# A change to a kernel

A Trainium2 kernel in Tile. Each change is traced through the code before it is run; then its result is given, and at the end why.

## The inputs

From the reference program:

~~~python
D_MODEL = 2048
BATCH = 1
SEQ = 256
DEPTH = 1
CHUNK = 64
ATTN_WIDTH = D_MODEL // 2
SSM_WIDTH = D_MODEL - ATTN_WIDTH
HEAD_DIM = 64
N_HEADS = ATTN_WIDTH // HEAD_DIM
LEFT_CHUNKS = 8
BAND_CHUNKS = LEFT_CHUNKS + 1
REL_FUTURE = CHUNK - 1
REL_PAST = 128
N_REL = REL_FUTURE + REL_PAST + 1
NEG_INF = -1e30
SSM_GROUP = 16
N_SSM_GROUPS = SSM_WIDTH // SSM_GROUP
SSM_STATE = 64
DT_MIN = 1e-3
DT_MAX = 1e-1
D_FF = 256 * ((8 * D_MODEL // 3 + 255) // 256)
CONV_WIDTH = 3
LN_EPS = 1e-5
DEEPNORM_ALPHA = (2.0 * DEPTH) ** 0.25
DEEPNORM_BETA = (8.0 * DEPTH) ** -0.25
kernel_name = "hybrid_s5_chunkattn_deepnorm_encoder"
_first_inputs = setup_inputs
_narrow_inputs = setup_inputs
~~~

The reference program's inputs, by name, type and shape:

~~~text
x: float32 [1, 256, 2048]
w_in: float32 [1, 2048, 4096]
attn_rel_bias: float32 [1, 16, 192]
ssm_a_re: float32 [1, 64, 64]
ssm_a_im: float32 [1, 64, 64]
ssm_log_dt: float32 [1, 64]
ssm_b_re: float32 [1, 64, 64, 16]
ssm_b_im: float32 [1, 64, 64, 16]
ssm_c_re: float32 [1, 64, 16, 64]
ssm_c_im: float32 [1, 64, 16, 64]
ssm_d: float32 [1, 64, 16]
w_glu: float32 [1, 1024, 1024]
b_glu: float32 [1, 1024]
g_attn_out: float32 [1, 1024]
g_ssm_out: float32 [1, 1024]
w_out: float32 [1, 2048, 2048]
ln1_g: float32 [1, 2048]
ln1_b: float32 [1, 2048]
w_ffn_in: float32 [1, 2048, 11264]
ffn_conv_w: float32 [1, 3, 5632]
ffn_conv_b: float32 [1, 5632]
w_ffn_out: float32 [1, 5632, 2048]
ln2_g: float32 [1, 2048]
ln2_b: float32 [1, 2048]
~~~

## The kernel

This version passes the check below. Parts that the changes do not touch are left out, as marked.

~~~python
import math
from collections import deque
from contextlib import ExitStack, nullcontext
import numpy as np
import concourse.bacc as bacc
import concourse.bass as bass
import concourse.tile as tile
from concourse import mybir
from concourse.bass_utils import run_bass_kernel_spmd
F32 = mybir.dt.float32
F32R = mybir.dt.float32r
I32 = mybir.dt.int32
AF = mybir.ActivationFunctionType
ALU = mybir.AluOpType
PSUM = bass.MemoryType.PSUM
DRAM = bass.MemoryType.DRAM
P = 128
SEQ = 256
DM = 2048
AW = 1024
NH = 16
G = 64
NST = 64
SG = 16
DFF = 5632
KT = DM // P
NF = DFF // P
NP_ = G // 2
EPS = 1e-5
ALPHA = 2.0 ** 0.25
NEG = -1e30
NPP = 8 + 8 + 8 + 16 + 16 + 44 * 4
def pack_a(w):
    k, n = w.shape
    return np.ascontiguousarray(
        w.reshape(k // 1024, 8, P, n // P, P).transpose(3, 0, 2, 1, 4)
    ).reshape(-1, P, 1024)
def pack_b(w):
    k, n = w.shape
    return np.ascontiguousarray(
        w.reshape(k // 256, 2, P, n // 512, 512).transpose(3, 0, 2, 1, 4)
    ).reshape(-1, P, 1024)
def cols(v):
    return np.ascontiguousarray(v.reshape(-1, P).T)
# ... lines 45 to 73 left out
    def gn(v):
        return v[alt].transpose(0, 2, 1).reshape(P, NP_)
    ldt = np.broadcast_to(ssm_log_dt[0][:, None], (G, NST))
    a["sa"] = np.ascontiguousarray(np.concatenate([gn(ssm_a_re[0]), gn(ssm_a_im[0]), gn(ldt)], axis=1))
    def gb(v, order):
        return v[order].transpose(0, 2, 1, 3).reshape(P, NP_ * SG)
    a["sb"] = np.ascontiguousarray(np.concatenate([gb(ssm_b_re[0], alt), gb(ssm_b_im[0], alt)], axis=1))
    cr = ssm_c_re[0].transpose(0, 2, 1)
    ci = ssm_c_im[0].transpose(0, 2, 1)
# ... lines 83 to 99 left out
class Builder:
    def __init__(self, nc, tc, ctx, I, out):
        self.nc, self.tc, self.ctx, self.I, self.out = nc, tc, ctx, I, out
        self.chunks = []
        self.sides = []
        self.queue = deque()
        self.credit = 0.0
    def fill(self):
        self.credit = min(self.credit + 1.0, 2.0)
        while self.queue and self.credit >= 1.0:
            f, c = self.queue.popleft()
            f()
            self.credit -= c
    def put(self, f, cost=1.0):
        self.queue.append((f, cost))
    def add(self, src, mm, post=None, hold=None):
        self.chunks.append((src, mm, post, hold))
    def side(self, start, gen, ahead=0):
        self.sides.append([start, gen, ahead])
    def dma_chunk(self, j):
        if j < len(self.chunks):
            raw = self.wp.tile([P, 1024], F32, tag="raw", bufs=4, name=f"raw{j}")
            self.nc.sync.dma_start(raw, self.chunks[j][0])
            self.raw[j] = raw
    def split_chunk(self, j, parts=1):
        if j < len(self.chunks) and j in self.raw:
# ... lines 126 to 129 left out
            else:
                hi = self.wp.tile([P, 1024], F32R, tag="hi", bufs=4, name=f"hi{j}")
                lo = self.wp.tile([P, 1024], F32R, tag="lo", bufs=4, name=f"lo{j}")
# ... lines 133 to 189 left out
            def low():
                nc.tensor.matmul(th(ps), lhsT=lo[:, w], rhs=th(x), start=False, stop=False)
# ... lines 192 to 216 left out
    def t1(self, shape, name):
        return self.ap_.tile(shape, F32, tag="t1", bufs=6, name=name)
    def bank(self, i, name):
        return self.pp.tile([P, 512], F32, tag=f"b{i}", name=name)
    def build(self):
        nc, tc, ctx, I = self.nc, self.tc, self.ctx, self.I
        pool = lambda n, **k: ctx.enter_context(tc.tile_pool(name=n, bufs=1, **k))
        self.cp = pool("cp")
        self.wp = pool("wp")
        self.bp = pool("bp")
        self.pp = pool("pp", space=PSUM)
        self.dp = pool("dp", space=DRAM)
        cp = self.cp
        self.ident = cp.tile([P, P], F32, name="ident")
        self.par = cp.tile([P, NPP], F32, name="par")
        self.ones = cp.tile([P, 1], F32, name="ones")
        self.eps = cp.tile([P, 1], F32, name="eps")
        self.rs = cp.tile([P, 4], F32, name="rs")
        o = 0
        names = [("g_attn", 8), ("g_ssm", 8), ("b_glu", 8), ("ln1g", 16), ("ln1b", 16),
                 ("w0", NF), ("w1", NF), ("w2", NF), ("cb", NF)]
        self.pv = {}
        for n, w in names:
            self.pv[n] = self.par[:, o:o + w]
            o += w
        with ExitStack() as st:
            self.ap_ = st.enter_context(tc.tile_pool(name="ap1", bufs=1))
            self.plan_phase1()
            self.run(self.first)
            self.chunks, self.sides = [], []
        with ExitStack() as st:
            self.fp = st.enter_context(tc.tile_pool(name="fp", bufs=2))
            self.plan_phase2()
            self.run()
    def plan_phase1(self):
        nc, I = self.nc, self.I
        ap, bp = self.ap_, self.bp
        self.xraw = bp.tile([P, KT, SEQ], F32, tag="d0", name="xraw")
        self.xs = bp.tile([P, KT, 512], F32R, tag="xs", name="xs")
        self.sq = nc.gpsimd
        self.prm = bp.tile([P, 4096], F32, tag="d3", name="prm")
        self.udr = self.dp.tile([8, P, 4, 64], F32, name="udr")
        self.kdr = self.dp.tile([2, 64, 512], F32, name="kdr")
        both = bp.tile([P, 2, 2 * AW], F32, tag="res", name="vtok")
        self.res1 = both[:, 0].rearrange("p (t c) -> p t c", t=2)
        self.cm2 = both[:, 1]
        def load(g, k=None):
            k = k or slice(2 * g, 2 * g + 2)
            nc.sync.dma_start(self.xraw[:, k], I["xT"][:, SEQ * k.start:SEQ * k.stop].rearrange("p (k t) -> p k t", t=SEQ))
        def split(g, k=None):
            k = k or slice(2 * g, 2 * g + 2)
            nc.scalar.copy(self.xs[:, k, 0:SEQ], self.xraw[:, k])
            nc.vector.tensor_tensor(self.xs[:, k, SEQ:], self.xraw[:, k],
                                    self.xs[:, k, 0:SEQ].bitcast(F32), op=ALU.subtract)
        def first():
            self.s5_load()
            raw = self.raw[0] = self.wp.tile([P, 1024], F32, tag="raw", bufs=4, name="raw0")
# ... lines 274 to 282 left out
            hi = self.wp.tile([P, 1024], F32R, tag="hi", bufs=4, name="hi0")
            lo = self.wp.tile([P, 1024], F32R, tag="lo", bufs=4, name="lo0")
# ... lines 285 to 301 left out
        def start():
            nc.vector.memset(self.ones, 1.0)
            nc.vector.memset(self.eps, EPS)
        self.start = start
        cur = {}
        def add_v(nb):
            for c in range(8):
                def mm(hi, lo, nb=nb, c=c):
                    if c == 0:
                        ids = (0, 1) if nb == 0 else (2, 5)
                        cur["pv"] = [self.bank(i, f"v{nb}{i}") for i in ids]
                    self.mm_b(cur["pv"], hi, lo, [self.xs[:, 2 * c], self.xs[:, 2 * c + 1]], c == 0, c == 7)
                def post(nb=nb):
                    nc.scalar.copy(self.res1[:, 0, nb * 512:(nb + 1) * 512], cur["pv"][0])
                    nc.vector.tensor_copy(self.res1[:, 1, nb * 512:(nb + 1) * 512], cur["pv"][1])
                self.add(I["wv"][8 * nb + c], mm, post if c == 7 else None)
        def add_u(f):
            for c in range(2):
                def mm(hi, lo, f=f, c=c):
                    if c == 0:
                        cur["ps"] = self.bank(f % 2, f"u{f}")
                    self.mm_a(cur["ps"], hi, lo, self.xs, 8 * c, c == 0, c == 1)
                self.add(I["wu"][2 * f + c], mm, (lambda f=f: self.evac_u(f, cur["ps"])) if c == 1 else None)
        add_v(0)
        for f in range(8):
            add_u(f)
        add_v(1)
        for j in range(8):
            for c in range(4):
                def mm(hi, lo, j=j, c=c):
                    if c % 2 == 0:
                        cur["ps"] = self.bank(c // 2, f"kq{j}{c}")
                    self.mm_a(cur["ps"], hi, lo, self.xs, 8 * (c % 2), c % 2 == 0, c % 2 == 1)
                post = None
                if c == 1:
                    post = lambda j=j: self.evac_k(j, cur["ps"])
                if c == 3:
                    post = lambda j=j: self.evac_q(j, cur["ps"])
                self.add(I["wkq"][4 * j + c], mm, post)
        def wo_attn(nb, c):
            def mm(hi, lo):
                if c == 0:
                    b0 = ((0, 1), (5, 6))[nb % 2]
                    cur["pa", nb] = [self.bank(i, f"oa{nb}{i}") for i in b0]
                self.mm_b(cur["pa", nb], hi, lo, [self.attnhl[:, 2 * c], self.attnhl[:, 2 * c + 1]], c == 0, c == 3)
            self.add(I["wo"][8 * nb + c], mm, (lambda: self.evac_oa(nb, cur["pa", nb])) if c == 3 else None)
        for nb, c in [(0, 0), (0, 1), (0, 2), (1, 0), (1, 1), (1, 2), (0, 3), (1, 3)]:
            wo_attn(nb, c)
# ... lines 350 to 352 left out
        for f in range(8):
            def mm(hi, lo, f=f):
                cur["ps"] = self.bank((2, 7, 3, 4)[f % 4], f"glu{f}")
                self.mm_a(cur["ps"], hi, lo, self.ssmhl, 0, True, True)
            self.add(I["wg"][f], mm, lambda f=f: self.evac_glu(f, cur["ps"]))
        for nb in range(4):
            for c in range(4):
                def mm(hi, lo, nb=nb, c=c):
                    if c == 0:
                        cur["po", nb] = [self.bank(2 * nb + i, f"os{nb}{i}") for i in range(2)]
                    if nb >= 2:
                        cur["held", nb, c] = (hi, lo)
                    self.mm_b(cur["po", nb], hi, lo, [self.gathl[:, 2 * c], self.gathl[:, 2 * c + 1]], c == 0, c == 3,
                              (0,) if nb >= 2 else (0, 1))
                def post(nb=nb, c=c):
                    self.evac_os(nb, cur["po", nb], (0,) if nb >= 2 else (0, 1))
                    if nb == 3:
                        self.x1_start()
# ... lines 371 to 382 left out
                if 4 * nb + c >= 8 and 4 * nb + c < 13:
                    hold = lambda m=4 * nb + c - 8: self.hold1(m)
                if nb == 0:
                    post = None
                elif (nb, c) == (1, 0):
                    post = lambda: self.evac_os(0, cur["po", 0], (0, 1))
                elif c < 3:
                    post = None
                self.add(I["wo"][8 * nb + 4 + c], mm, post, hold)
        self.kz = [ap.tile([P, SEQ], F32, name=f"kz{h}") for h in range(2)]
        self.qt = ap.tile([P, SEQ], F32, name="qt")
        self.sqa = ap.tile([P, SEQ], F32, name="sqa")
        self.sqs = ap.tile([P, SEQ], F32, name="sqs")
# ... lines 396 to 398 left out
        self.kcm = bp.tile([P, 2048], F32, tag="d4b", name="kcm")
# ... lines 400 to 408 left out
    def evac_ab(self, ps, name, scale=None):
        t = self.t1([P, SEQ], name)
        if scale is None:
            self.nc.scalar.copy(t, ps[:, SEQ:])
        else:
            self.nc.scalar.mul(t, ps[:, SEQ:], scale)
        return t
    def evac_u(self, f, ps):
        nc = self.nc
        t = self.evac_ab(ps, f"ub{f}")
        u = self.t1([P, 4, 64], f"ut{f}")
        nc.vector.tensor_tensor(u[:, ::-1].rearrange("p t c -> p c t"), ps[:, 0:SEQ].rearrange("p (c t) -> p c t", t=4),
                                t.rearrange("p (c t) -> p c t", t=4), op=ALU.add)
        with self.tc.high_priority(300):
            self.put_u(f, u)
    def put_u(self, f, u):
        self.sq.dma_start(self.udr[f], u)
        if f % 4 == 3:
            if f == 3:
                self.up = self.bp.tile([P, NP_, 64], F32, tag="d4a", name="up")
            h = f // 4
            self.up_ready = h + 1
            src = self.udr[4 * h:4 * h + 4].rearrange("f (r g p) s c -> g s p (f r) c", r=4, g=2)
            for g in range(2):
                for s in range(4):
                    r0 = g * 64 + s * SG
                    self.sq.dma_start(self.up[r0:r0 + SG, 16 * h:16 * h + 16], src[g, s])
    def evac_k(self, j, ps):
        nc = self.nc
        t = self.evac_ab(ps, f"kb{j}")
        for h in range(2):
            r = slice(64 * h, 64 * h + 64)
            nc.vector.tensor_tensor(self.kz[h][r], ps[r, 0:SEQ], t[r], op=ALU.add)
    def evac_q(self, j, ps):
        nc = self.nc
        t = self.evac_ab(ps, f"qb{j}", 0.125)
        nc.vector.scalar_tensor_tensor(self.qt, ps[:, 0:SEQ], 0.125, t, op0=ALU.mult, op1=ALU.add)
    def s5_load(self):
        nc, I, ap, bp = self.nc, self.I, self.ap_, self.bp
        self.pofs = 0
        self.sa = self.ptile(3, NP_)
        self.sb = self.ptile(2, NP_, SG)
        self.sc = self.ptile(2, NP_, SG)
        self.sd = ap.tile([64 + SG, 2, 16], F32, name="sd")
        self.scb = bp.tile([P, 2, NP_, 32], F32, tag="s", name="scb")
        loc = self.loc = bp.tile([P, 2, 2, 8, P], F32, tag="d1", name="loc")
        nc.gpsimd.memset(loc[0:64, :, :, :, 64:128], 0.0)
        nc.gpsimd.memset(loc[64:128, :, :, :, 0:64], 0.0)
        nc.gpsimd.memset(self.kz[0][64:128], 0.0)
        nc.gpsimd.memset(self.kz[1][0:64], 0.0)
    def s5_late_load(self):
        nc, I = self.nc, self.I
# ... lines 461 to 464 left out
        for _ in range(6):
# ... lines 466 to 470 left out
        for _ in range(2):
# ... lines 472 to 474 left out
    def ptile(self, *dims):
        n = math.prod(dims)
        t = self.prm[:, self.pofs:self.pofs + n]
        self.pofs += n
        if len(dims) == 2:
            t = t.rearrange("p (a b) -> p a b", a=dims[0])
        elif len(dims) == 3:
            t = t.rearrange("p (a b c) -> p a b c", a=dims[0], b=dims[1])
        return t
    def s5_params(self):
        nc, ap, bp = self.nc, self.ap_, self.bp
        V = nc.vector
        ops = []
        named = {}
        def T(tag=None):
            if tag is None:
                return self.ptile(NP_)
            if tag not in named:
                named[tag] = self.ptile(NP_)
            return named[tag]
        def tt(o, a, b, op):
            ops.append((0.2, lambda: V.tensor_tensor(o, a, b, op=op)))
        def ts(o, a, s1, op0, s2=None, op1=None):
            ops.append((0.2, lambda: V.tensor_scalar(o, a, s1, s2, op0=op0, **({} if s2 is None else dict(op1=op1)))))
        def stt(o, a, s, b, op0, op1):
            ops.append((0.2, lambda: V.scalar_tensor_tensor(o, a, s, b, op0=op0, op1=op1)))
        MUL, ADD, SUB = ALU.mult, ALU.add, ALU.subtract
        MAGIC = 12582912.0
        are, aim, ldt = self.sa[:, 0], self.sa[:, 1], self.sa[:, 2]
        k, r, p = T("e0"), T("e1"), T("e2")
        ki = ap.tile([P, NP_], I32, name="ki")
        xc = T("e3")
        def exp(o, x):
            ts(xc, x, -87.0, ALU.max, 88.0, ALU.min)
            ts(k, xc, 1.4426950408889634, MUL, MAGIC, ADD)
            ts(k, k, MAGIC, SUB)
            stt(r, k, -0.693359375, xc, MUL, ADD)
            stt(r, k, 2.12194440e-4, r, MUL, ADD)
            ts(p, r, 1.0 / 5040, MUL)
            for c in (1.0 / 720, 1.0 / 120, 1.0 / 24, 1.0 / 6, 0.5, 1.0):
                stt(p, p, c, r, ADD, MUL)
            ts(k, k, 127.0, ADD, 8388608.0, MUL)
            ops.append((0.2, lambda: V.tensor_copy(ki, k)))
            stt(o, p, 1.0, ki.bitcast(F32), ADD, MUL)
        dt, th, dec = T(), T(), T()
        I = self.I
# ... lines 521 to 523 left out
        exp(dec, dec)
        ts(k, th, 0.6366197723675814, MUL, MAGIC, ADD)
        ts(k, k, MAGIC, SUB)
        stt(r, k, -1.5703125, th, MUL, ADD)
        stt(r, k, -4.83751296997e-4, r, MUL, ADD)
        stt(r, k, -7.54978995489e-8, r, MUL, ADD)
        stt(r, k, -5.39030295e-15, r, MUL, ADD)
        r2, sn, cs = T("e3"), T(), T()
        tt(r2, r, r, MUL)
        ts(p, r2, 1.0 / 362880, MUL)
        for c in (-1.0 / 5040, 1.0 / 120, -1.0 / 6):
            stt(p, p, c, r2, ADD, MUL)
        stt(sn, p, 1.0, r, ADD, MUL)
        ts(p, r2, -1.0 / 3628800, MUL)
        for c in (1.0 / 40320, -1.0 / 720, 1.0 / 24, -0.5):
            stt(p, p, c, r2, ADD, MUL)
        ts(cs, p, 1.0, ADD)
        odd, hh, b1, z, ev = T("e3"), T("e1"), T("e2"), T(), T()
        ts(z, k, 0.5, MUL, MAGIC, ADD)
        ts(z, z, MAGIC, SUB)
        stt(z, z, -2.0, k, MUL, ADD)
        tt(odd, z, z, MUL)
        tt(hh, k, odd, SUB)
        ts(z, hh, 0.25, MUL, MAGIC, ADD)
        ts(z, z, MAGIC, SUB)
        ts(hh, hh, 0.5, MUL)
        stt(z, z, -2.0, hh, MUL, ADD)
        tt(b1, z, z, MUL)
        a1r, a1i = T(), T()
        ts(ev, odd, -1.0, MUL, 1.0, ADD)
        x1, x2, x3 = T(), T(), T()
        tt(x1, sn, ev, MUL)
        tt(x2, cs, odd, MUL)
        tt(x1, x1, x2, ADD)
        tt(x2, cs, ev, MUL)
        tt(x3, sn, odd, MUL)
        tt(x2, x2, x3, ADD)
        tt(z, b1, odd, SUB)
        tt(z, z, z, MUL)
        ts(b1, b1, -2.0, MUL, 1.0, ADD)
        ts(z, z, -2.0, MUL, 1.0, ADD)
        tt(x1, x1, b1, MUL)
        tt(x2, x2, z, MUL)
        PA = self.PA = self.ptile(2, 4, NP_)
        A1 = self.ptile(2, NP_)
        a1r, a1i = A1[:, 0], A1[:, 1]
        tt(a1r, dec, x2, MUL)
        tt(a1i, dec, x1, MUL)
        zr, den, t0, t1 = T(), T(), T(), T()
        ts(zr, a1r, -1.0, ADD)
        tt(t0, are, are, MUL)
        tt(t1, aim, aim, MUL)
        tt(den, t0, t1, ADD)
        ops.append((0.2, lambda: V.reciprocal(den, den)))
        FA = self.FA = self.ptile(2, 4, NP_)
        tt(t0, zr, are, MUL)
        tt(t1, a1i, aim, MUL)
        tt(t0, t0, t1, ADD)
        tt(FA[:, 0, 0], t0, den, MUL)
        tt(t0, a1i, are, MUL)
        tt(t1, zr, aim, MUL)
        tt(t0, t0, t1, SUB)
        tt(FA[:, 1, 0], t0, den, MUL)
        def cmul(o, ia, a, b, w):
            (orr, oi), (ar, ai), (br, bi) = o, a, b
            tt(t0, ar, br, MUL)
            tt(t1, ai, bi, MUL)
            tt(orr, t0, t1, SUB)
            tt(x1, ar, bi, MUL)
            tt(x2, ai, br, MUL)
            tt(oi, x1, x2, ADD)
        pa = lambda i: (PA[:, 0, i], PA[:, 1, i])
        fa = lambda i: (FA[:, 0, i], FA[:, 1, i])
        for i in range(1, 4):
            cmul(fa(i), None, fa(i - 1), (a1r, a1i), None)
        ops.append((0.5, lambda: self.reorder(A1, PA[:, :, 0])))
        ts(self.scb[:, 1], self.scb[:, 1], -1.0, MUL)
        MB = self.MB = bp.tile([P, 2, NP_, 4, SG], F32, tag="d0", name="MB")
        tmp = bp.tile([P, 2, NP_, 4, SG], F32, tag="d2", name="mbt")
        def big(eng, o, a, b, op, done=None):
            def f():
                eng.tensor_tensor(o, a, b, op=op)
                if done is not None:
                    self.mb_ready = done
            ops.append((0.7 if eng is V else 0.0, f))
        for pg in range(4):
            pr = slice(8 * pg, 8 * pg + 8)
            sh = [P, 8, 4, SG]
            fr = FA[:, 0, :, pr].rearrange("p e c -> p c e").unsqueeze(3).broadcast_to(sh)
            fi = FA[:, 1, :, pr].rearrange("p e c -> p c e").unsqueeze(3).broadcast_to(sh)
            br = self.sb[:, 0, pr].unsqueeze(2).broadcast_to(sh)
            bi = self.sb[:, 1, pr].unsqueeze(2).broadcast_to(sh)
            big(V, tmp[:, 1, pr], fi, br, MUL)
            big(V, MB[:, 1, pr], fr, bi, MUL)
            big(V, MB[:, 1, pr], MB[:, 1, pr], tmp[:, 1, pr], ADD)
            big(V, tmp[:, 0, pr], fi, bi, MUL)
            big(V, MB[:, 0, pr], fr, br, MUL)
            big(V, MB[:, 0, pr], MB[:, 0, pr], tmp[:, 0, pr], SUB, pg + 1)
        cmul(pa(1), None, pa(0), pa(0), None)
        cmul(pa(2), None, pa(1), pa(0), None)
        cmul(pa(3), None, pa(1), pa(1), None)
        cA = self.cA = ap.tile([P, 2, NP_], F32, name="cA")
        cB = self.cB = ap.tile([P, 2, NP_], F32, name="cB")
        ops.append((0.2, lambda: V.tensor_copy(cA[:, 0], PA[:, 0, 3])))
        ops.append((0.2, lambda: V.tensor_copy(cA[:, 1], PA[:, 0, 3])))
        ts(cB[:, 0], PA[:, 1, 3], -1.0, MUL)
        ops.append((0.2, lambda: V.tensor_copy(cB[:, 1], PA[:, 1, 3])))
        ts(self.sc[:, 1], self.sc[:, 1], -1.0, MUL)
        yield from self.paced(ops, 1.7)
        self.par_done = True
    def reorder(self, a, o):
        nc = self.nc
        ps = self.bank(3, "swap")
        for h in range(2):
            nc.tensor.matmul(ps[64 * h:64 * h + 64, 0:2 * NP_], lhsT=self.ident[:, 64 - 64 * h:128 - 64 * h],
                             rhs=a.rearrange("p r c -> p (r c)"), start=True, stop=True, tile_position=(0, 64 * h))
        sw = ps[:, 0:2 * NP_].rearrange("p (r c b) -> p b r c", r=2, b=2)
        a = a.rearrange("p r (c b) -> p b r c", b=2)
        o = o.rearrange("p r (c b) -> p b r c", b=2)
        for h in range(2):
            r = slice(64 * h, 64 * h + 64)
            nc.vector.tensor_copy(o[r, h], a[r, h])
            nc.vector.tensor_copy(o[r, 1 - h], sw[r, h])
    def paced(self, ops, budget):
        have = 0.0
        for cost, f in ops:
            f()
            have += cost
            if have >= budget:
                have -= budget
                yield
        yield
    def s5_loc(self):
        nc, bp = self.nc, self.bp
        loc, put = self.loc, self.put
        st = {}
        def lt(pg, ri):
            def mm(i):
                if i == 0:
                    st[0] = self.bank((6, 7)[ri], f"lt{pg}{ri}")
                c = pg * 8 + 2 * i
                nc.tensor.transpose(st[0][:, P * i:P * i + P],
                                    self.MB[:, ri, c:c + 2].rearrange("p c e q -> p (c e q)"), self.ident)
            def evac():
                for g2 in range(2):
                    r = slice(64 * g2, 64 * g2 + 64)
                    nc.scalar.copy(loc[r, pg % 2, ri, :, r], st[0][r].rearrange("p (i n) -> p i n", n=64))
            for i in range(4):
                put(lambda i=i: mm(i))
            put(evac, 0)
        def ll(q, ri):
            def mm(i, g2):
                if i == 0 and g2 == 0:
                    st[1] = self.bank((3, 4)[ri], f"ll{q}{ri}")
                r = slice(64 * g2, 64 * g2 + 64)
                nc.tensor.matmul(st[1][r, 64 * i:64 * i + 64], lhsT=loc[:, q % 2, ri, i, r], rhs=self.up[:, q * 8 + i],
                                 start=True, stop=True, tile_position=(0, 64 * g2))
            def evac():
                nc.scalar.copy(self.X[:, ri, q * 8:q * 8 + 8], st[1].rearrange("p (i c) -> p i c", c=64))
            for i in range(8):
                for g2 in range(2):
                    put(lambda i=i, g2=g2: mm(i, g2), 0.25)
            put(evac, 0)
        def both(f, pg):
            for ri in range(2):
                f(pg, ri)
        def drained():
            while self.queue:
                yield
            yield
        for pg in range(2):
            while self.mb_ready <= pg:
                yield
            yield
            both(lt, pg)
            yield
        while self.mb_ready < 4 or self.up_ready < 1:
            yield
        self.X = bp.tile([P, 2, NP_, 64], F32, tag="d2", name="X")
        yield from drained()
        yield
        both(ll, 0)
        both(lt, 2)
        yield from drained()
        both(ll, 1)
        both(lt, 3)
        yield from drained()
        self.lt_done = True
        while self.up_ready < 2:
            yield
        yield
        both(ll, 2)
        both(ll, 3)
        yield from drained()
        self.loc_done = True
        yield
    def s5_scan(self):
        while not self.loc_done:
            yield
        V, X, ap = self.nc.vector, self.X, self.ap_
        def step(c):
            s = X[:, :, :, c]
            t = X[:, :, :, c + 1]
            u = ap.tile([P, 2, NP_], F32, tag="su", bufs=2, name=f"su{c}")
            w = ap.tile([P, 2, NP_], F32, tag="sw", bufs=2, name=f"sw{c}")
            V.tensor_tensor(u, s[:, ::-1], self.cB, op=ALU.mult)
            V.tensor_tensor(w, s, self.cA, op=ALU.mult)
            V.tensor_tensor(u, u, t, op=ALU.add)
            V.tensor_tensor(t, w, u, op=ALU.add)
        yield from self.paced([(1.0, lambda c=c: step(c)) for c in range(63)], 2.5)
        for _ in range(2):
            yield
        yield from self.s5_y()
    def s5_kstack(self):
        nc, bp, ap = self.nc, self.bp, self.ap_
        while self.mb_ready < 4:
            yield
        kst = self.kcm[:, 0:512].rearrange("p (g q c) -> p g q c", g=2, q=SG)
        st = {}
        def mm(i, ri, h):
            if not st:
                st[0] = self.bank(2, "ks")
            pr = 16 * h + i
            nc.tensor.matmul(st[0][64 * h:64 * h + 64, 32 * i:32 * i + 32],
                             lhsT=self.MB[:, ri, pr].rearrange("p e q -> p (e q)"),
                             rhs=self.scb[:, ri, pr], start=ri == 0, stop=ri == 1,
                             tile_position=(0, 64 * h))
        for i in range(16):
            for ri in range(2):
                for h in range(2):
                    self.put(lambda i=i, ri=ri, h=h: mm(i, ri, h), 0.5)
        while self.queue:
            yield
        ps = st[0]
        for b in range(2):
            nc.scalar.copy(kst[:, b].rearrange("p q (x g) -> p q x g", g=2),
                           ps.rearrange("p (x b g q) -> p b q x g", b=2, g=2, q=SG)[:, b])
        yield
        for h in range(2):
            d = slice(64 * h, 64 * h + SG)
            for g2 in range(2):
                dd = self.t1([P, SG, 16], f"dd{g2}{h}")
                nc.vector.tensor_tensor(dd[d], self.ident[d, d].unsqueeze(2).broadcast_to([SG, SG, 16]),
                                        self.sd[d, g2].unsqueeze(1).broadcast_to([SG, SG, 16]), op=ALU.mult)
                nc.vector.tensor_tensor(kst[d, g2], kst[d, g2], dd[d], op=ALU.add)
        self.k_done = True
        nc.sync.dma_start(self.kdr.rearrange("h p c -> (h p) c"), self.kcm[:, 0:512])
        while not self.loc_done:
            yield
        Kt = self.Kt = bp.tile([P, 2, P, 16], F32, tag="d1", name="Kt")
        nc.gpsimd.memset(Kt, 0.0)
        yield
        for g2 in range(2):
            for i in range(4):
                n = SG * (i + 1)
                c0 = 32 * i + SG * g2
                nc.sync.dma_start(Kt[g2 * 64 + 64 - n:g2 * 64 + 64, :, c0:c0 + SG, :].rearrange("p h m c -> p h (m c)"),
                                    self.kdr[:, 0:n, g2 * 256:(g2 + 1) * 256].rearrange("h p c -> p h c"))
        yield
    def s5_cm(self):
        nc, bp, ap = self.nc, self.bp, self.ap_
        Gp = nc.gpsimd
        self.CM = []
        while not self.par_done:
            yield
        t0, t1 = [self.kcm[:, 1024 + 512 * i:1536 + 512 * i].rearrange("p (c e q) -> p c e q", c=8, e=4)
                  for i in range(2)]
        sh = [P, 8, 4, SG]
        for pg in range(4):
            while pg in (1, 3) and not (self.k_done and self.lt_done):
                yield
            if pg == 0:
                CM = self.cm2.rearrange("p (r c m) -> p r c m", r=2, c=8)
            elif pg == 1:
                two = bp.tile([P, 2, 2, 8, P], F32, tag="d0", name="CM")
                CM = two[:, 0]
            elif pg == 2:
                CM = two[:, 1]
            else:
                CM = bp.tile([P, 2, 8, P], F32, tag="s", name="CM3")
            self.CM.append(CM)
            cz = CM.rearrange("p r c (e g q) -> p g (r c e) q", g=2, q=SG)
            Gp.memset(cz[0:64, 1], 0.0)
            Gp.memset(cz[64:128, 0], 0.0)
            pr = slice(8 * pg, 8 * pg + 8)
            ar = self.PA[:, 0, :, pr].rearrange("p e c -> p c e").unsqueeze(3).broadcast_to(sh)
            ai = self.PA[:, 1, :, pr].rearrange("p e c -> p c e").unsqueeze(3).broadcast_to(sh)
            cr = self.sc[:, 0, pr].unsqueeze(2).broadcast_to(sh)
            ci = self.sc[:, 1, pr].unsqueeze(2).broadcast_to(sh)
            for ri in range(2):
                Gp.tensor_tensor(t0, cr if ri == 0 else ci, ar, op=ALU.mult)
                Gp.tensor_tensor(t1, ci if ri == 0 else cr, ai, op=ALU.mult)
                for g2 in range(2):
                    r = slice(64 * g2, 64 * g2 + 64)
                    o = self.CM[pg][r, ri].rearrange("p c (e g q) -> p g c e q", g=2, q=SG)[:, g2]
                    Gp.tensor_tensor(o, t0[r], t1[r], op=ALU.add if ri == 0 else ALU.subtract)
                yield
            self.cm_ready = pg + 1
    def s5_y(self):
        nc, bp = self.nc, self.bp
        X, Kt, CM, up = self.X, self.Kt, self.CM, self.up
        for pg in range(4):
            while self.cm_ready <= pg:
                yield
            if pg == 0:
                ysh = self.ysh = bp.tile([P, 8, SEQ], F32, tag="d4b", name="ysh")
            ps = self.bank((3, 4)[pg % 2], f"y{pg}")
            for f in range(2):
                for i in range(4):
                    m = slice(32 * i, 32 * i + 32)
                    for t in range(3):
                        for r in range(4):
                            l = 4 * f + r
                            pr = 8 * pg + l
                            o = ps[32 * r:32 * r + 32, f * SEQ + i * 64:f * SEQ + (i + 1) * 64]
                            if t == 0:
                                a = dict(lhsT=Kt[:, pr // 16, m, pr % 16], rhs=up[:, pr])
                            else:
                                a = dict(lhsT=CM[pg][:, t - 1, l, m], rhs=X[:, t - 1, pr, 0:63])
                                o = o[:, 1:64]
                            nc.tensor.matmul(o, start=t == 0, stop=t == 2, tile_position=(0, 32 * r), **a)
                nc.vector.tensor_copy(ysh[:, 2 * pg + f].rearrange("p (c i) -> p i c", i=4),
                                      ps[:, f * SEQ:(f + 1) * SEQ].rearrange("p (i c) -> p i c", i=4))
            yield
        hl = self.ssmhl = bp.tile([P, 8, 512], F32R, tag="d2", name="ssmhl")
        nc.scalar.activation(ysh, ysh, AF.Gelu_apprx_tanh)
        for h in range(4):
            k = slice(2 * h, 2 * h + 2)
            nc.scalar.copy(hl[:, k, 0:SEQ], ysh[:, k])
            nc.vector.tensor_tensor(hl[:, k, SEQ:], ysh[:, k], hl[:, k, 0:SEQ].bitcast(F32), op=ALU.subtract)
        yield
    def evac_glu(self, f, ps):
        nc, ap = self.nc, self.ap_
        if f == 0:
            self.gathl = self.bp.tile([P, 8, 512], F32R, tag="d0", name="gathl")
            self.bh = self.cp.tile([P, 8], F32, name="bh")
            nc.vector.tensor_scalar(self.bh, self.pv["b_glu"], 0.5, None, op0=ALU.mult)
        t = self.evac_ab(ps, f"gb{f}")
        s = self.t1([P, SEQ], f"gs{f}")
        nc.vector.tensor_tensor(s, ps[:, 0:SEQ], t, op=ALU.add)
        nc.scalar.activation(s, s, AF.Tanh, bias=self.bh[:, f:f + 1], scale=0.5)
        y = self.ysh[:, f]
        gt = self.t1([P, SEQ], f"gt{f}")
        nc.vector.scalar_tensor_tensor(gt, s, 1.0, y, op0=ALU.add, op1=ALU.mult)
        self.square(self.sqs, gt, f)
        sc = self.t1([P, SEQ], f"gc{f}")
        nc.vector.tensor_scalar(sc, gt, self.pv["g_ssm"][:, f:f + 1], None, op0=ALU.mult)
        nc.scalar.copy(self.gathl[:, f, 0:SEQ], sc)
        nc.vector.tensor_tensor(self.gathl[:, f, SEQ:], sc, self.gathl[:, f, 0:SEQ].bitcast(F32), op=ALU.subtract)
    def square(self, acc, a, f):
        nc = self.nc
        if f == 0:
            nc.scalar.square(acc, a)
        else:
            q = self.t1([P, SEQ], f"sq{self.nsq()}")
            nc.scalar.square(q, a)
            nc.gpsimd.tensor_tensor(acc, acc, q, op=ALU.add)
    def nsq(self):
        self._n = getattr(self, "_n", 0) + 1
        return self._n
    def rms(self, w):
        nc = self.nc
        acc = (self.sqa, self.sqs)[w]
        ps = self.bank((7, 7)[w], f"rms{w}")
        for tt in range(2):
# ... lines 889 to 893 left out
        if w == 1:
            nc.vector.tensor_scalar(r, r, half, None, op0=ALU.mult)
        yield
    def attention(self, j):
        nc, ap, I = self.nc, self.ap_, self.I
        kz, qt = self.kz, self.qt
        v = self.res1
        st = {}
        def load(h):
            b = st["b", h] = ap.tile([P, 256], F32, tag="band", bufs=2, name=f"bd{j}{h}")
            nc.sync.dma_start(b, I["band"][2 * j + h])
        def scores(h):
            ps = st["S", h] = self.bank(5 + h, f"S{j}{h}")
            nc.tensor.matmul(ps[:, 0:256], lhsT=qt[:, P:2 * P], rhs=kz[h], start=True, stop=True)
            nc.tensor.matmul(ps[:, 256:384], lhsT=qt[:, 0:P], rhs=kz[h][:, 0:P], start=True, stop=True)
        def soft(h):
            ps, b = st["S", h], st["b", h]
            s = ap.tile([P, 384], F32, tag="sT", bufs=2, name=f"sT{j}{h}")
            m = ap.tile([P, 8], F32, tag="mx", bufs=2, name=f"mx{j}{h}")
            spans = ((0, 256), (256, 384))
            for t, (a, e) in enumerate(spans):
                nc.vector.tensor_tensor_reduce(s[:, a:e], ps[:, a:e], b[:, 256 - (e - a):], 1.0, -3e38, ALU.add, ALU.max, m[:, t:t + 1])
            nc.vector.tensor_scalar(m[:, 2:4], m[:, 0:2], -1.0, None, op0=ALU.mult)
            for t, (a, e) in enumerate(spans):
                nc.scalar.activation(s[:, a:e], s[:, a:e], AF.Exp, bias=m[:, 2 + t:3 + t], accum_out=m[:, 4 + t:5 + t])
            st["s", h], st["m", h] = s, m
        def norm(h):
            s, m = st["s", h], st["m", h]
            nc.vector.reciprocal(m[:, 6:8], m[:, 4:6])
            for t, (a, e) in enumerate(((0, 256), (256, 384))):
                nc.vector.tensor_scalar(s[:, a:e], s[:, a:e], m[:, 6 + t:7 + t], None, op0=ALU.mult)
        def trans(h):
            s = st["s", h]
            ps = self.bank(7, f"T{j}{h}")
            nc.tensor.transpose(ps[:, 0:128], s[:, 256:384], self.ident)
            nc.tensor.transpose(ps[:, 128:256], s[:, 0:128], self.ident)
            nc.tensor.transpose(ps[:, 256:384], s[:, 128:256], self.ident)
            pt = st["pt", h] = ap.tile([P, 384], F32, tag="pT", name=f"pT{j}{h}")
            nc.scalar.copy(pt, ps[:, 0:384])
        def pv(h):
            if h == 0:
                st["o"] = self.bank(2, f"O{j}")
            pt = st["pt", h]
            c0 = (2 * j + h) * 64
            o = st["o"][64 * h:64 * h + 64]
            nc.tensor.matmul(o[:, 0:256], lhsT=v[:, 0, c0:c0 + 64], rhs=pt[:, 0:256], start=True, stop=False,
                             tile_position=(0, 64 * h))
            nc.tensor.matmul(o[:, 128:256], lhsT=v[:, 1, c0:c0 + 64], rhs=pt[:, 256:384], start=False, stop=True,
                             tile_position=(0, 64 * h))
        def evac():
            ps = st["o"][:, 0:256]
            if j == 0:
                self.attnhl = self.bp.tile([P, 8, 512], F32R, tag="d3", name="attnhl")
            self.square(self.sqa, ps, j)
            a = self.t1([P, SEQ], f"ag{j}")
            nc.scalar.mul(a, ps, self.pv["g_attn"][:, j:j + 1])
            nc.scalar.copy(self.attnhl[:, j, 0:SEQ], a)
            nc.vector.tensor_tensor(self.attnhl[:, j, SEQ:], a, self.attnhl[:, j, 0:SEQ].bitcast(F32), op=ALU.subtract)
        load(0)
        load(1)
# ... lines 954 to 974 left out
    def load_x(self):
        self.res = self.bp.tile([P, 2, DM], F32, tag="res", name="res")
        for tt in range(2):
            self.nc.sync.dma_start(self.res[:, tt], self.I["xtok"][tt])
        self.st1 = [self.cp.tile([P, n, 6], F32, name=f"st1{n}") for n in (4, 8)]
# ... lines 980 to 983 left out
        for tt in range(2):
            for nb in range(4):
                r = self.res[:, tt, nb * 512:(nb + 1) * 512]
                self.nc.vector.scalar_tensor_tensor(r, r, ALPHA, self.pa[:, tt, nb * 512:(nb + 1) * 512],
                                                    op0=ALU.mult, op1=ALU.add)
                yield
    def evac_oa(self, nb, pss):
        if nb == 0:
            self.pa = self.bp.tile([P, 2, DM], F32, tag="xs", name="pa")
            for _ in self.rms(0):
                pass
        for tt in range(2):
            self.nc.scalar.mul(self.pa[:, tt, nb * 512:(nb + 1) * 512], pss[tt], self.rs[:, tt:tt + 1])
    def evac_os(self, nb, pss, tts, cs=slice(0, 512)):
        if nb == 0:
            for _ in self.rms(1):
                pass
        for tt in tts:
            r = self.res[:, tt, nb * 512 + cs.start:nb * 512 + cs.stop]
            self.nc.vector.scalar_tensor_tensor(r, pss[tt][:, cs], self.rs[:, 2 + tt:3 + tt], r, op0=ALU.mult, op1=ALU.add)
            self.stats(self.st1[tt], tt, nb, r, cs)
    def stats(self, st, tt, nb, r, cs):
        w = (512, 256)[tt]
        for i in range((cs.stop - cs.start) // w):
            self.nc.vector.bn_stats(st[:, (nb * 512 + cs.start) // w + i], r[:, i * w:(i + 1) * w])
    def hold1(self, c):
        if c < 2:
            if c == 0:
                self.h2 = self.bp.tile([P, 4, 1024], F32R, tag="d2", name="held2")
            return self.h2[:, 2 * c], self.h2[:, 2 * c + 1]
        t = self.bp.tile([P, 2, 1024], F32R, tag=("d4a", "d4b", "s")[c - 2], name=f"held{c}")
        return t[:, 0], t[:, 1]
    def x1_start(self):
        self.oa = self.bp.tile([P, 4, 512], F32, tag="d1", name="lnt")
        self.x1 = self.bp.tile([P, KT, 512], F32R, tag="xs", name="x1s")
    def ln1(self, tt):
        nc = self.nc
        mv = self.norm_stats(self.st1[tt], f"mv1{tt}")
        nm = self.cp.tile([P, 1], F32, name=f"nm1{tt}")
        nc.vector.scalar_tensor_tensor(nm, mv[:, 0:1], -1.0, mv[:, 3:4], op0=ALU.mult, op1=ALU.mult)
        for q in range(4):
            r = self.res[:, tt, q * 512:(q + 1) * 512]
            if tt == 1 and q == 3:
                nc.scalar.activation(r, r, AF.Identity, bias=nm, scale=mv[:, 3:4])
            else:
                nc.vector.tensor_scalar(r, r, mv[:, 0:1], mv[:, 3:4], op0=ALU.subtract, op1=ALU.mult)
            ps = self.bank(q, f"lt{tt}{q}")
            t = self.oa[:, q].rearrange("p (k t) -> p k t", t=P)
# ... lines 1032 to 1040 left out
            nc.vector.tensor_copy(h, t)
            nc.vector.tensor_tensor(self.x1[:, k, tt * SEQ + P:tt * SEQ + SEQ], t, h.bitcast(F32), op=ALU.subtract)
    def norm_stats(self, st, name):
        nc = self.nc
        mv = self.cp.tile([P, 4], F32, name=name)
        nc.vector.bn_aggr(mv[:, 0:2], st)
        nc.scalar.activation(mv[:, 2:3], mv[:, 1:2], AF.Sqrt, bias=self.eps)
        nc.vector.reciprocal(mv[:, 3:4], mv[:, 2:3])
        return mv
    def plan_phase2(self):
        nc, I, cp, fp = self.nc, self.I, self.cp, self.fp
        held = {}
        def hid(f):
            i, n, tag = (f // 8, 8, f"d{f // 8}") if f < 32 else (f // 4 - 4, 4, ("d4a", "d4b", "s")[(f - 32) // 4])
            if i not in held:
                held[i] = self.bp.tile([P, n, 512], F32R, tag=tag, name=f"hid{i}")
            return held[i][:, f % n]
        self.hidf = hid
        self.gp = [fp.tile([P, SEQ + 2], F32, name=f"gp{i}", bufs=1) for i in range(2)]
        def start():
            for i in range(2):
                nc.gpsimd.memset(self.gp[i][:, 0:2], 0.0)
            self.split_chunk(3)
            for c in range(4):
                fmm(0, c, *self.hl[c], 0)
            self.ln1(1)
        self.start = start
        cur = {}
        def fmm(f, c, hi, lo, part):
            if c % 2 == 0 and part != 1:
                cur[c // 2] = self.bank(4 + (2 * f + c // 2 + 2) % 4, f"f{f}{c}")
            self.mm_f(cur[c // 2], hi, lo, 8 * (c % 2), c % 2 == 0, c % 2 == 1, part)
        for f in range(NF):
            for c in range(4):
                def mm(hi, lo, f=f, c=c):
                    fmm(f, c, hi, lo, 1 if f == 0 else None)
                post = None
                if c == 1:
                    post = lambda f=f: self.evac_gate(f, cur[0])
                if c == 3:
                    post = lambda f=f: self.evac_val(f, cur[1])
                self.add(I["wf"][4 * f + c], mm, post)
        L0 = 14
        HC = (slice(0, 256), slice(256, 512))
        for nb in range(4):
            for c in range(22):
                def mm(hi, lo, nb=nb, c=c):
                    if c == 0:
                        cur["po"] = [self.bank(2 * (nb % 2) + i, f"d{nb}{i}") for i in range(2)]
                        cur["p2"] = (cur["po"], cur["po"] if nb < 3 else [None, self.bank(4, "d32")])
                    late = nb == 3 and c >= L0
                    if late:
                        cur["held", c] = (hi, lo)
                    acts = [hid(2 * c), hid(2 * c + 1)]
                    if nb < 3:
                        self.mm_b(cur["po"], hi, lo, acts, c == 0, c == 21)
                    else:
                        self.mm_b(cur["po"], hi, lo, acts, c == 0, c == 21, (0,))
                        if not late:
                            for ps, cs in zip(cur["p2"], HC):
                                self.mm_b(ps, hi, lo, acts, c == 0, False, (1,), cs)
                def post(nb=nb):
                    self.evac_down(nb, cur["po"], (0,) if nb == 3 else (0, 1))
                    if nb == 3:
                        self.ln2(0)
                        for ps, cs in zip(cur["p2"], HC):
                            for c in range(L0, 22):
                                hi, lo = cur["held", c]
                                self.mm_b(ps, hi, lo, [hid(2 * c), hid(2 * c + 1)], False, c == 21, (1,), cs)
                            self.evac_down(nb, ps, (1,), cs)
                        self.ln2(1)
                hold = None
                if nb == 3 and L0 <= c < L0 + 6:
                    hold = lambda c=c: self.hold2(c - L0)
                self.add(I["wd"][22 * nb + c], mm, post if c == 21 else None, hold)
        self.side(12, self.residual())
        self.side(178, self.load_gb2())
    def residual(self):
        nc, fp = self.nc, self.fp
        for q in range(8):
            c = slice(q * 256, (q + 1) * 256)
            g = fp.tile([P, 256], F32, tag="rg", name=f"rg{q}")
            b = fp.tile([P, 256], F32, tag="rb", name=f"rb{q}")
# ... lines 1124 to 1127 left out
            for tt in range(2):
                r = self.res[:, tt, c]
                nc.gpsimd.tensor_tensor(r, r, g, op=ALU.mult)
                nc.gpsimd.tensor_tensor(r, r, b, op=ALU.add)
            yield
    def hold2(self, m):
        if m % 2 == 0:
            self.h2 = self.bp.tile([P, 4, 1024], F32R, tag=f"d{m // 2}", name=f"heldd{m}")
        return self.h2[:, 2 * (m % 2)], self.h2[:, 2 * (m % 2) + 1]
    def load_gb2(self):
        nc = self.nc
        t = self.bp.tile([P, 2, DM], F32, tag="xs", name="gb2")
        self.g2, self.b2 = t[:, 0], t[:, 1]
        nc.sync.dma_start(self.g2, self.I["rows"][2].partition_broadcast(P))
        nc.sync.dma_start(self.b2, self.I["rows"][3].partition_broadcast(P))
        self.st2 = [self.cp.tile([P, n, 6], F32, name=f"st2{n}") for n in (4, 8)]
        yield
    def halves(self, ps, name):
        v = ps.rearrange("p (t h c) -> p t h c", t=2, h=2)
        t = self.fp.tile([P, SEQ], F32, tag="fb", name=name)
        tv = t.rearrange("p (t c) -> p t c", t=2)
        self.nc.scalar.copy(tv, v[:, :, 1])
        return v[:, :, 0], t, tv
    def evac_gate(self, f, ps):
        nc, fp = self.nc, self.fp
        p0, _, t = self.halves(ps, f"ga{f}")
        g = self.gp[f % 2]
        nc.vector.tensor_tensor(g[:, 2:].rearrange("p (t c) -> p t c", t=2), p0, t, op=ALU.add)
        w = lambda n: self.pv[n][:, f:f + 1]
        a = fp.tile([P, SEQ], F32, tag="ca", name=f"ca{f}")
        nc.scalar.activation(a, g[:, 2:], AF.Identity, bias=w("cb"), scale=w("w2"))
        nc.vector.scalar_tensor_tensor(a, g[:, 1:SEQ + 1], w("w1"), a, op0=ALU.mult, op1=ALU.add)
        nc.vector.scalar_tensor_tensor(a, g[:, 0:SEQ], w("w0"), a, op0=ALU.mult, op1=ALU.add)
        nc.scalar.activation(a, a, AF.Gelu_apprx_tanh)
        self.ga = a
    def evac_val(self, f, ps):
        nc, fp = self.nc, self.fp
        p0, t, tv = self.halves(ps, f"va{f}")
        nc.vector.tensor_tensor(tv, p0, tv, op=ALU.add)
        h = fp.tile([P, SEQ], F32, tag="hv", name=f"hv{f}")
        nc.vector.tensor_tensor(h, t, self.ga, op=ALU.mult)
        o = self.hidf(f)
        nc.scalar.copy(o[:, 0:SEQ], h)
        nc.vector.tensor_tensor(o[:, SEQ:], h, o[:, 0:SEQ].bitcast(F32), op=ALU.subtract)
    def evac_down(self, nb, pss, tts, cs=slice(0, 512)):
        nc = self.nc
        for tt in tts:
            r = self.res[:, tt, nb * 512 + cs.start:nb * 512 + cs.stop]
            nc.vector.scalar_tensor_tensor(r, r, ALPHA, pss[tt][:, cs], op0=ALU.mult, op1=ALU.add)
            self.stats(self.st2[tt], tt, nb, r, cs)
    def ln2(self, tt):
        nc = self.nc
        mv = self.norm_stats(self.st2[tt], f"mv2{tt}")
        nm = self.cp.tile([P, 1], F32, name=f"nm2{tt}")
        nc.vector.scalar_tensor_tensor(nm, mv[:, 0:1], -1.0, mv[:, 3:4], op0=ALU.mult, op1=ALU.mult)
        W = 416
        S = (DM - W) // 3
# ... lines 1185 to 1196 left out
def build(nc, tc, I, out):
    with ExitStack() as ctx:
        Builder(nc, tc, ctx, I, out).build()
def kernel(**inputs):
    arrays = host_layout(**{k: np.asarray(v) for k, v in inputs.items()})
    nc = bacc.Bacc("TRN2", target_bir_lowering=False, num_devices=1)
    I = {}
    for k, v in arrays.items():
        I[k] = nc.dram_tensor(k, v.shape, mybir.dt.from_np(v.dtype), kind="ExternalInput").ap()
    out = nc.dram_tensor("out_0_dram", (SEQ, DM), F32, kind="ExternalOutput").ap()
    with tile.TileContext(nc) as tc:
        build(nc, tc, I, out)
    r = run_bass_kernel_spmd(nc, [arrays], core_ids=[0])
    return r.results[0]["out_0_dram"].reshape(1, SEQ, DM)
~~~

## The check

Each version is built for the chip and then run in the instruction-level simulator with its race detector on. The run must end, and the outputs must be finite and agree with the reference within bounds. A version can fail by a data race, a semaphore race, a deadlock, NaN or inf, wrong values, a read of memory that it has not written, or a refusal by the build. The simulator fills memory that was never written with NaN and refuses most reads of bytes that still belong to an earlier tile. Tile gives a tile its slot at its first write; tiles of one tag take their slots in the order in which the code first writes them, while other ready work may be reordered; a deadlock over slots is found when the kernel is built.

## Change 1, to the kernel above

~~~diff
--- before.py
+++ after.py
@@ -622,12 +622,23 @@
         cmul(pa(1), None, pa(0), pa(0), None)
         cmul(pa(2), None, pa(1), pa(0), None)
         cmul(pa(3), None, pa(1), pa(1), None)
-        cA = self.cA = ap.tile([P, 2, NP_], F32, name="cA")
-        cB = self.cB = ap.tile([P, 2, NP_], F32, name="cB")
-        ops.append((0.2, lambda: V.tensor_copy(cA[:, 0], PA[:, 0, 3])))
-        ops.append((0.2, lambda: V.tensor_copy(cA[:, 1], PA[:, 0, 3])))
-        ts(cB[:, 0], PA[:, 1, 3], -1.0, MUL)
-        ops.append((0.2, lambda: V.tensor_copy(cB[:, 1], PA[:, 1, 3])))
+        QR = self.QR = ap.tile([P, 2, NP_, 8], F32, name="QR")
+        QI = self.QI = ap.tile([P, 2, NP_, 8], F32, name="QI")
+        q0, q1 = [ap.tile([P, NP_, 4], F32, name=f"q{i}") for i in range(2)]
+        ops.append((0.2, lambda: V.tensor_copy(QR[:, 0, :, 0], PA[:, 0, 3])))
+        ops.append((0.2, lambda: V.tensor_copy(QI[:, 1, :, 0], PA[:, 1, 3])))
+        for n in (1, 2, 4):
+            br, bi = [q.unsqueeze(2).broadcast_to([P, NP_, n]) for q in (QR[:, 0, :, n - 1], QI[:, 1, :, n - 1])]
+            ar, ai = QR[:, 0, :, 0:n], QI[:, 1, :, 0:n]
+            s0, s1 = q0[:, :, 0:n], q1[:, :, 0:n]
+            tt(s0, ar, br, MUL)
+            tt(s1, ai, bi, MUL)
+            tt(QR[:, 0, :, n:2 * n], s0, s1, SUB)
+            tt(s0, ar, bi, MUL)
+            tt(s1, ai, br, MUL)
+            tt(QI[:, 1, :, n:2 * n], s0, s1, ADD)
+        ops.append((0.3, lambda: V.tensor_copy(QR[:, 1], QR[:, 0])))
+        ops.append((0.3, lambda: V.tensor_scalar(QI[:, 0], QI[:, 1], -1.0, None, op0=ALU.mult)))
         ts(self.sc[:, 1], self.sc[:, 1], -1.0, MUL)
         yield from self.paced(ops, 1.7)
         self.par_done = True
@@ -720,20 +731,38 @@
     def s5_scan(self):
         while not self.loc_done:
             yield
-        V, X, ap = self.nc.vector, self.X, self.ap_
-        def step(c):
-            s = X[:, :, :, c]
-            t = X[:, :, :, c + 1]
-            u = ap.tile([P, 2, NP_], F32, tag="su", bufs=2, name=f"su{c}")
-            w = ap.tile([P, 2, NP_], F32, tag="sw", bufs=2, name=f"sw{c}")
-            V.tensor_tensor(u, s[:, ::-1], self.cB, op=ALU.mult)
-            V.tensor_tensor(w, s, self.cA, op=ALU.mult)
-            V.tensor_tensor(u, u, t, op=ALU.add)
-            V.tensor_tensor(t, w, u, op=ALU.add)
-        yield from self.paced([(1.0, lambda c=c: step(c)) for c in range(63)], 2.5)
-        for _ in range(2):
-            yield
+        V, ap = self.nc.vector, self.ap_
+        X = self.X.rearrange("p r c (b k) -> p r c b k", k=8)
+        QR, QI = self.QR, self.QI
+        ops = []
+        def madd(cost, o, s, ar, ai, shape, name):
+            n = math.prod(shape[1:])
+            def f():
+                u, w = (ap.tile([P, 2, 512], F32, tag=t, name=f"{t}{name}")[:, :, 0:n // 2] for t in ("su", "sw"))
+                u, w = (self.shaped(t, shape) for t in (u, w))
+                V.tensor_tensor(u, s[:, ::-1], ai, op=ALU.mult)
+                V.tensor_tensor(w, s, ar, op=ALU.mult)
+                V.tensor_tensor(u, u, o, op=ALU.add)
+                V.tensor_tensor(o, w, u, op=ALU.add)
+            ops.append((cost, f))
+        sh = [P, 2, NP_, 8]
+        one = lambda q, k: q[:, :, :, k]
+        for k in range(1, 8):
+            bc = lambda q: one(q, 0).unsqueeze(3).broadcast_to(sh)
+            madd(2.7, X[:, :, :, :, k], X[:, :, :, :, k - 1], bc(QR), bc(QI), sh, f"l{k}")
+        for b in range(1, 8):
+            madd(1.1, X[:, :, :, b, 7], X[:, :, :, b - 1, 7], one(QR, 7), one(QI, 7), [P, 2, NP_], f"c{b}")
+        sh2 = [P, 2, NP_, 7]
+        for b in range(1, 8):
+            madd(2.4, X[:, :, :, b, 0:7], X[:, :, :, b - 1, 7].unsqueeze(3).broadcast_to(sh2),
+                 QR[:, :, :, 0:7], QI[:, :, :, 0:7], sh2, f"a{b}")
+        yield from self.paced(ops, 3.0)
         yield from self.s5_y()
+    @staticmethod
+    def shaped(t, shape):
+        if len(shape) == 3:
+            return t
+        return t.rearrange("p r (c k) -> p r c k", k=shape[3])
     def s5_kstack(self):
         nc, bp, ap = self.nc, self.bp, self.ap_
         while self.mb_ready < 4:
@@ -782,7 +811,7 @@
         yield
     def s5_cm(self):
         nc, bp, ap = self.nc, self.bp, self.ap_
-        Gp = nc.gpsimd
+        Gp, V = nc.gpsimd, nc.vector
         self.CM = []
         while not self.par_done:
             yield
@@ -811,12 +840,12 @@
             cr = self.sc[:, 0, pr].unsqueeze(2).broadcast_to(sh)
             ci = self.sc[:, 1, pr].unsqueeze(2).broadcast_to(sh)
             for ri in range(2):
-                Gp.tensor_tensor(t0, cr if ri == 0 else ci, ar, op=ALU.mult)
-                Gp.tensor_tensor(t1, ci if ri == 0 else cr, ai, op=ALU.mult)
+                V.tensor_tensor(t0, cr if ri == 0 else ci, ar, op=ALU.mult)
+                V.tensor_tensor(t1, ci if ri == 0 else cr, ai, op=ALU.mult)
                 for g2 in range(2):
                     r = slice(64 * g2, 64 * g2 + 64)
                     o = self.CM[pg][r, ri].rearrange("p c (e g q) -> p g c e q", g=2, q=SG)[:, g2]
-                    Gp.tensor_tensor(o, t0[r], t1[r], op=ALU.add if ri == 0 else ALU.subtract)
+                    V.tensor_tensor(o, t0[r], t1[r], op=ALU.add if ri == 0 else ALU.subtract)
                 yield
             self.cm_ready = pg + 1
     def s5_y(self):
~~~

### Trace

1. Hunks in order.
 - s5_params: `cA`, `cB` go. New tiles in pool `ap1`: `QR`, `QI` [128,2,32,8] and `q0`, `q1` [128,32,4]. Vector ops build the powers 1 to 8.
 - s5_scan: the 63-step chain becomes 7 local steps, 7 carry steps and 7 apply steps on X (tag d2). Tags `su`, `sw` become [128,2,512], with `bufs` falling back to the pool's 1. Budget is 3.0, and the two trailing yields go.
 - `shaped`: a new static method.
 - s5_cm: six arithmetic calls per `pg` move from gpsimd to vector. The memsets stay on `Gp`.
 - No PSUM bank and no hand-written semaphore is touched.

2. Powers table. Index 0 receives `PA[:, 0, 3]` and `PA[:, 1, 3]`, the same pair that filled cA and cB.
 - n=1: slice 0:1 times index 0 gives index 1, power 2.
 - n=2: slice 0:2 times index 1 gives indices 2 and 3, powers 3 and 4.
 - n=4: slice 0:4 times index 3 gives indices 4 to 7, powers 5 to 8.
 - The real part is `s0 - s1` and the imaginary part `s0 + s1`, with both products taken before the index range n:2n is written. Only `QR[:, 0]` and `QI[:, 1]` are read until the two closing ops fill `QR[:, 1]` and `QI[:, 0] = -QI[:, 1]`.
 - Every element of both tables is written, and q0/q1 slices are written before being read. The table holds.

3. Does the blocked scan equal the chain? In `u = s[:, ::-1] * ai`, row 0 is -ai·im and row 1 is ai·re. `w = s * ar`, then o + u + w: a complex multiply-add.
 - Local k=1: X[b,1] += A·X[b,0] for all eight b. k=4 uses X[b,3], already updated. k=7 ends each block.
 - Carry b=1: X[1,7] += A^8·X[0,7] through index 7. b=4 takes the finished X[3,7]; b=7 takes X[6,7].
 - Apply b=1: X[1,k] += A^(k+1)·X[0,7] for k 0..6 through `QR[:, :, :, 0:7]`; b=7 uses X[6,7], final after the carries. Elements at k=7 are not written by the apply steps.
 - Column 63 also gets its value, while s5_y reads `0:63`. Values agree with the recurrence.

4. Shapes of the scratch. Local: n = 2·32·8 = 512, so the slice is 0:256 and `shaped` splits it into 32×8. Carry: n = 64, slice 0:32, three dimensions, returned as is. Apply: n = 448, slice 0:224, split 32×7. The inner generator's iterable `(u, w)` is evaluated before u and w are rebound. All match their operands. Only half of each scratch tile is ever used, however: 4096 bytes are reserved for at most 2048 live.

5. Operand rules. Vector inputs X, QR, QI and scratch all start at partition 0 in SBUF. Free patterns have at most three dimensions (r, c, b or k). In s5_cm, `t0[r]`, `t1[r]` and the destination all start at partition 0 or 64 together, so there is no quadrant mismatch. The moved operations are float32 multiply, add and subtract, which Vector has. Legal.

6. Ordering after the move to Vector. The `Gp.memset` of the off-halves and Vector's writes of the on-halves go to different partitions of one tile, and Tile generates the semaphores. t0/t1 now pass Vector to Vector, and those dependencies are tracked the same way. `su`/`sw` with one slot: u is first written, w is first written, the last reader of both is the fourth op, and the next madd's first writes follow all of these. No cycle.

7. Emission order. `self.QR` is bound when s5_params builds its list, and s5_scan reads it only after `loc_done`. The power ops follow `mb_ready = 4` in the list by about 8 cost units (three cmul and the new ops), some five yields at 1.7. s5_loc still has several drained phases after that point, so the writes are emitted ahead. Kt is created within kstack's next yields after `loc_done`; the scan costs 43.4/3.0, about 14 yields, so s5_y comes later. How `run` advances the sides is left out.

8. Space. Are the new tiles affordable? Bytes per partition, with slots for every tag:
 - bp: d0 16384 (16·256·4), d1 16384, d2 16384, d3 16384, xs 16·512·4 = 32768, res 16384, d4a 8192, d4b 8192, s 8192. Sum 139264.
 - wp: raw, hi, lo at 4·4096 each = 49152. Running total 188416.
 - cp: ident 512, par 232·4 = 928, and ones, eps, rs, bh, st1, st2, the mv and nm tiles at roughly 1000. About 2400 in all; ident and par alone give 189856.
 - ap before the change: kz 2048, qt 1024, sqa and sqs 2048, t1 6144, sd 128, ki 128, band 2048, sT 3072, mx 64, pT 1536 = 18240. Then old su/sw 1024 and cA/cB 512 give 19776.
 - Before: 189856 + 19776 = 209632, about 211 KB with the small cp tiles.

9. The limit. The Trainium skill's SBUF page gives 224 KiB active less 16 KiB of DMA-descriptor scratch: about 208 KiB. The old version fits with one to three KB to spare, consistent with the check it passes.

10. After the change, ap is 18240 + QR/QI 2·2048 + q0/q1 2·512 + su/sw 2·4096 = 18240 + 4096 + 1024 + 8192 = 31552. Counting only ident and par in cp: 189856 + 31552 = 221408, which exceeds about 212,800 by about 8,600.
 - Could anything be released? `cp`, `wp`, `bp` are entered on `ctx` and live throughout; `ap1` is open for the whole of phase 1; `fp` opens only afterwards and does not add. Without `offset=`, different tags do not share slots.
 - Left-out lines can only add tags to this sum, since every counted tile is printed.
 - Only if the scratch were not reserved in full would 221408 fit in 229376. The kernel issues DMAs from gpsimd (`self.sq = nc.gpsimd`), whose descriptor rings live in that carve-out, and nothing printed shrinks it.

11. Weighing. The arithmetic, shapes, engine operands and ordering all close. The space sum does not: growth is 11776 bytes net where only a few KB were free. This is met at build time, before any simulation, on every schedule. The forecast is a build refusal because pool `ap1` does not fit; the remaining doubt is the exact size of the scratch reserve.

Verdict before the run: the build refuses it (chance of passing: 13 in 100).

### Result

The version was refused by the build.

~~~text
ValueError: Not enough space for pool "ap1" with 30.8125 kb per partition, max_allocated=0 in MemoryType.SB. There was 21.5 kb per partition left
  Pool allocated at kernel.py:243
  line 1237, in kernel: build(nc, tc, I, out)
  line 1227, in build: with ExitStack() as ctx:
~~~

## Trying a fix

Steps 8 to 10 found this. Step 10's 31552 bytes are the message's 30.8125 kb for pool "ap1"; 21.5 kb left is 22016 bytes. A repair must remove 9536 bytes. Halving `su`/`sw` saves only 4096, so existing `kcm` scratch is reused and the duplicate real row dropped.

~~~diff
--- before.py
+++ after.py
@@ -623,20 +623,20 @@
         cmul(pa(2), None, pa(1), pa(0), None)
         cmul(pa(3), None, pa(1), pa(1), None)
-        QR = self.QR = ap.tile([P, 2, NP_, 8], F32, name="QR")
+        QR = ap.tile([P, NP_, 8], F32, name="QR")
+        self.QR = QR[:, :, :].unsqueeze(1).broadcast_to([P, 2, NP_, 8])
         QI = self.QI = ap.tile([P, 2, NP_, 8], F32, name="QI")
-        q0, q1 = [ap.tile([P, NP_, 4], F32, name=f"q{i}") for i in range(2)]
-        ops.append((0.2, lambda: V.tensor_copy(QR[:, 0, :, 0], PA[:, 0, 3])))
+        q0, q1 = [self.kcm[:, 1024 + 512 * i:1152 + 512 * i].rearrange("p (c k) -> p c k", k=4) for i in range(2)]
+        ops.append((0.2, lambda: V.tensor_copy(QR[:, :, 0], PA[:, 0, 3])))
         ops.append((0.2, lambda: V.tensor_copy(QI[:, 1, :, 0], PA[:, 1, 3])))
         for n in (1, 2, 4):
-            br, bi = [q.unsqueeze(2).broadcast_to([P, NP_, n]) for q in (QR[:, 0, :, n - 1], QI[:, 1, :, n - 1])]
-            ar, ai = QR[:, 0, :, 0:n], QI[:, 1, :, 0:n]
+            br, bi = [q.unsqueeze(2).broadcast_to([P, NP_, n]) for q in (QR[:, :, n - 1], QI[:, 1, :, n - 1])]
+            ar, ai = QR[:, :, 0:n], QI[:, 1, :, 0:n]
             s0, s1 = q0[:, :, 0:n], q1[:, :, 0:n]
             tt(s0, ar, br, MUL)
             tt(s1, ai, bi, MUL)
-            tt(QR[:, 0, :, n:2 * n], s0, s1, SUB)
+            tt(QR[:, :, n:2 * n], s0, s1, SUB)
             tt(s0, ar, bi, MUL)
             tt(s1, ai, br, MUL)
             tt(QI[:, 1, :, n:2 * n], s0, s1, ADD)
-        ops.append((0.3, lambda: V.tensor_copy(QR[:, 1], QR[:, 0])))
         ops.append((0.3, lambda: V.tensor_scalar(QI[:, 0], QI[:, 1], -1.0, None, op0=ALU.mult)))
         ts(self.sc[:, 1], self.sc[:, 1], -1.0, MUL)
@@ -739,6 +739,5 @@
             n = math.prod(shape[1:])
             def f():
-                u, w = (ap.tile([P, 2, 512], F32, tag=t, name=f"{t}{name}")[:, :, 0:n // 2] for t in ("su", "sw"))
-                u, w = (self.shaped(t, shape) for t in (u, w))
+                u, w = (self.shaped(self.kcm[:, 1024 + 512 * i:1024 + 512 * i + n], shape) for i in range(2))
                 V.tensor_tensor(u, s[:, ::-1], ai, op=ALU.mult)
                 V.tensor_tensor(w, s, ar, op=ALU.mult)
@@ -762,6 +761,6 @@
     def shaped(t, shape):
         if len(shape) == 3:
-            return t
-        return t.rearrange("p r (c k) -> p r c k", k=shape[3])
+            return t.rearrange("p (r c) -> p r c", r=2)
+        return t.rearrange("p (r c k) -> p r c k", r=2, k=shape[3])
     def s5_kstack(self):
         nc, bp, ap = self.nc, self.bp, self.ap_
~~~

`ap1` falls by 8192 for `su`/`sw`, 1024 for `q0`/`q1` and 1024 for the real row, to 21312 bytes against 22016. Power ops precede `par_done`; scan and `s5_cm` each write and consume the shared `kcm` halves between yields, before `ysh` takes `d4b`. Remaining risks are a left-out use of those halves and the shorter scan reaching `ysh` before `s5_cm` ends, hidden until now by the space refusal. Chance of passing: 77 in 100.

The patched version passed the check.

The run confirms that the reduced `ap1` fits and that the shared `kcm` halves pass; it was not run on a chip. By the count all three savings are needed: any two of them free at most 9216 of the 9536 bytes. That no left-out line uses those halves cannot be read from the printed lines; the pass shows only that no such use does harm. The patch cures the fault and keeps the blocked scan. It gives up separate scratch: scan and `s5_cm` now take turns on the same bytes.

## Why change 1 failed

The rule comes from the message: a pool must fit in the space left by the pools still open, here `cp`, `wp` and `bp`. The Trainium skill's about 208 KiB usable agrees with it, with `cp` at about 2400 bytes. Before the change, the small `su`, `sw`, `cA` and `cB` protected these lines: `ap1` asked for 19776 bytes and had 2240 to spare.

On a chip. The build refuses this version, so no program exists and nothing reaches a chip.

The trace in hindsight. Steps 8 to 10 decided it. Two steps are false. Step 1: "six arithmetic calls per `pg`" should be eight, two products and two combines for each of two `ri`. Step 6: the memsets and Vector writes "go to different partitions of one tile"; both cover partitions 0 to 63 and 64 to 127, and differ in the `g` columns: `cz[0:64, 1]` against `g2` = 0.

The result settles the doubt over the scratch reserve and the small `cp` tiles: the true overrun is larger than step 10's about 8,600, which left those tiles out. Step 7 rested on the unprinted `run`; the patched version passed with the shorter scan.

To carry over. When a change adds or widens tiles in a pool, add up that pool in bytes per partition, counting each tag at its largest full tile shape times `bufs` and not at the slice used, and compare the sum with what the other open pools leave.
